# A change to a kernel

A Trainium2 kernel in Tile. Each change is traced through the code before it is run; then its result is given, and at the end why.

## The inputs

From the reference program:

~~~python
D_MODEL = 1024
BATCH = 1
SEQ = 256
DEPTH = 2
HEAD_DIM = 64
N_Q_HEADS = 8
N_KV_HEADS = 2
Q_PER_KV = N_Q_HEADS // N_KV_HEADS
ATTN_WIDTH = N_Q_HEADS * HEAD_DIM
KV_WIDTH = N_KV_HEADS * HEAD_DIM
N_BRANCH = 3
SSM_WIDTH = D_MODEL - ATTN_WIDTH
SSM_GROUP = 16
N_SSM_GROUPS = SSM_WIDTH // SSM_GROUP
SSM_STATE = 64
MIX_WIDTH = ATTN_WIDTH + SSM_WIDTH
PROJ_WIDTH = ATTN_WIDTH + 6 * KV_WIDTH + N_BRANCH * N_Q_HEADS + SSM_WIDTH
CMP_LEN = 32
CMP_STRIDE = 16
SLC_LEN = 64
N_SEL = 16
WINDOW = 512
Q_BLOCK = 128
DT_MIN = 1e-3
DT_MAX = 1e-1
D_FF = 2816
N_EXPERTS = 8
TOP_K = 2
N_DENSE = (DEPTH + 1) // 2
N_MOE = DEPTH // 2
DEEPNORM_ALPHA = (2.0 * DEPTH) ** 0.25
DEEPNORM_BETA = (8.0 * DEPTH) ** -0.25
LN_EPS = 1e-5
RMS_EPS = 1e-6
kernel_name = 'hybrid_nsa_s5_moe_deepnorm_block'
~~~

The reference program's inputs, by name, type and shape:

~~~text
x: float32 [1, 256, 1024]
c: float32 [1, 1024]
w_in: float32 [2, 1024, 1816]
cmp_pos_k: float32 [2, 32, 64]
cmp_pos_v: float32 [2, 32, 64]
cmp_w1_k: float32 [2, 32, 64, 64]
cmp_w2_k: float32 [2, 64, 64]
cmp_w1_v: float32 [2, 32, 64, 64]
cmp_w2_v: float32 [2, 64, 64]
ssm_a_re: float32 [2, 32, 64]
ssm_a_im: float32 [2, 32, 64]
ssm_log_dt: float32 [2, 32]
ssm_b_re: float32 [2, 32, 64, 16]
ssm_b_im: float32 [2, 32, 64, 16]
ssm_c_re: float32 [2, 32, 16, 64]
ssm_c_im: float32 [2, 32, 16, 64]
ssm_d: float32 [2, 32, 16]
ssm_w_glu: float32 [2, 512, 512]
norm_attn: float32 [2, 512]
norm_ssm: float32 [2, 512]
w_out: float32 [2, 1024, 1024]
ada_w: float32 [2, 1024, 6144]
ada_b: float32 [2, 6144]
ln_g: float32 [2, 2, 1024]
ln_b: float32 [2, 2, 1024]
ffn_w_gate: float32 [1, 1024, 2816]
ffn_w_up: float32 [1, 1024, 2816]
ffn_w_down: float32 [1, 2816, 1024]
moe_router: float32 [1, 1024, 8]
moe_w_gate: float32 [1, 8, 1024, 2816]
moe_w_up: float32 [1, 8, 1024, 2816]
moe_w_down: float32 [1, 8, 2816, 1024]
~~~

## The kernel

This version passes the check below. Parts that the changes do not touch are left out, as marked.

~~~python
import math
from contextlib import ExitStack
import concourse.bass as bass
import concourse.tile as tile
from concourse import mybir
from concourse.masks import make_identity
F32 = mybir.dt.float32
F32R = mybir.dt.float32r
BF = mybir.dt.bfloat16
I32 = mybir.dt.int32
U32 = mybir.dt.uint32
AF = mybir.ActivationFunctionType
OP = mybir.AluOpType
# ... lines 14 to 16 left out
KT = 8
SEQ = 256
NT = 2
DEPTH = 2
ALPHA = (2.0 * DEPTH) ** 0.25
D_FF = 2816
NB = D_FF // 256
NEXP = 8
LN_EPS = 1e-5
RMS_EPS = 1e-6
NEG = -1.0e30
# ... lines 28 to 37 stand in the diff
TAPS = {}
class Trunk:
    def __init__(self, tc, ctx, io):
        self.tc, self.nc, self.ctx, self.io = tc, tc.nc, ctx, io
        self.cp = ctx.enter_context(tc.tile_pool(name="const", bufs=1))
        self.rawp = ctx.enter_context(tc.tile_pool(name="raw", bufs=4))
        self.act = ctx.enter_context(tc.tile_pool(name="act", bufs=1))
        self.ps = ctx.enter_context(tc.tile_pool(name="ps", bufs=1, space=PSUM))
# ... lines 46 to 49 left out
    def bank(self, tag="B"):
        return self.ps.tile([128, 512], F32, tag=tag, name="bank" + tag, bufs={"A": 2, "B": 3, "C": 2, "D": 1}[tag])
# ... lines 52 to 63 left out
    def split(self, src, dst_view=None, m=512, into=None):
        nc = self.nc
        H, L = into or (self.mx.tile([128, self.wide], F32R, tag=n, name=n, bufs=self.nhl)[:, :m] for n in "HL")
        if dst_view is None and len(src.shape) == 3:
# ... lines 68 to 70 left out
        nc.scalar.activation(Hv, src, AF.Copy)
# ... lines 72 to 78 left out
    def consts(self):
        nc, cp = self.nc, self.cp
        self.ident = cp.tile([128, 128], F32, name="ident")
        make_identity(nc, self.ident)
        self.identb = cp.tile([128, 128], BF, name="identb")
        nc.vector.tensor_copy(self.identb, self.ident)
        self.ones = cp.tile([128, 128], F32, name="ones")
        nc.vector.memset(self.ones, 1.0)
        self.mhalf = cp.tile([128, 1], F32, name="mhalf")
        nc.vector.memset(self.mhalf, -0.5)
        stage = self.mx.tile([128, 8, 128], F32, tag="qT", name="stage", bufs=1)
        self.stage = stage
        zz = stage[:, 6, :]
        nc.vector.memset(zz, 0.0)
        cm = stage[:, 7, :]
        nc.gpsimd.affine_select(out=cm, in_=zz, compare_op=OP.is_ge, fill=NEG,
                                base=0, pattern=[[-1, 128]], channel_multiplier=1)
        self.cmask = cp.tile([128, 2, 128], BF, name="cmask")
        for i in range(2):
            nc.vector.tensor_copy(self.cmask[:, i, :], cm)
        self.kmask = cp.tile([128, NT, 16], F32, name="kmask")
        for tt in range(NT):
            nc.gpsimd.affine_select(out=self.kmask[:, tt, :], in_=zz[:, 0:16], compare_op=OP.is_ge,
                                    fill=NEG, base=128 * tt - 31, pattern=[[-16, 16]],
                                    channel_multiplier=1)
        self.bm = cp.tile([128, 8], F32, name="bm")
        nc.vector.tensor_reduce(self.bm, self.ident.rearrange("p (h n) -> p h n", h=8),
                                axis=AX.X, op=OP.add)
    def params(self):
        nc, cp, io = self.nc, self.cp, self.io
        self.mod = [cp.tile([128, 48], F32, name=f"mod{l}") for l in range(DEPTH)]
# ... lines 110 to 114 left out
        first = self.ada_unit(0, 0, 0)
        ldt = cp.tile([16, 2, 2], F32, name="ldt")
# ... lines 117 to 121 left out
        self.early = [first, self.ada_unit(0, 0, 1)]
# ... lines 123 to 132 left out
        self.mod = [cp.tile([128, 48], F32, name=f"mod{l}") for l in range(DEPTH)]
        pt = self.bank("C")
        nc.tensor.transpose(pt[:, :8], stc, self.ident[:8, :8])
        cc = cp.tile([128, 8], F32, name="cc")
        nc.vector.tensor_copy(cc, pt[:, :8])
        th = cp.tile([128, 8], F32, name="cth")
        nc.scalar.activation(th, cc, AF.Tanh, scale=0.5)
        nc.vector.tensor_scalar(th, th, 0.5, 0.5, op0=OP.mult, op1=OP.add)
        self.cpad = cp.tile([128, 8, 32], F32, name="cpad")
        nc.vector.memset(self.cpad, 0.0)
        nc.vector.tensor_mul(self.cpad[:, :, 0], cc, th)
        pt = self.bank("C")
        nc.tensor.transpose(pt[:, :96], stb, self.ident[:96, :96])
        self.adab = cp.tile([128, 96], F32, name="adab")
        nc.vector.tensor_copy(self.adab, pt[:, :96])
        v = self.adab.rearrange("p (l a s k) -> p l a s k", l=2, a=2, s=3)
        for l in range(DEPTH):
            nc.vector.tensor_scalar(v[:, l, :, 1:3, :], v[:, l, :, 1:3, :], 1.0, None, op0=OP.add)
        yield
        self.par = cp.tile([128, 3, DEPTH, 16], F32, name="par")
        for l in range(DEPTH):
            nc.vector.tensor_copy(stg[0:16, l].rearrange("q (e p) -> q e p", e=2),
                                  ldt[:, l].unsqueeze(2).to_broadcast([16, 2, 64]))
            pt = self.bank("C")
# ... lines 157 to 163 left out
        for l in range(DEPTH):
            pt = self.bank("C")
            nc.tensor.transpose(pt[:, :92], stg[:92, l], self.ident[:92, :92])
            pc = cp.tile([128, 44], F32, name=f"pcol{l}")
            nc.vector.tensor_copy(pc, pt[:, 48:92])
            nc.vector.tensor_scalar(pc[:, 36:40], pc[:, 36:40], 0.25, None, op0=OP.mult)
            self.pcol.append(pc)
        pt = self.bank("C")
        nc.tensor.transpose(pt[:, :64], stn, self.ident[:64, :64])
        self.lnc = cp.tile([128, 2, 4, 8], F32, name="lnc")
# ... lines 174 to 178 left out
    def ada(self, l, ds, early=()):
        nc = self.nc
        pt = self.bank("D")
        for k in range(KT):
            t = early[k] if k < len(early) else self.ada_unit(l, ds, k)
            for q in range(4):
                nc.tensor.matmul(pt[32 * q:32 * q + 32, :], self.cpad[:, k, :], t[:, 512 * q:512 * q + 512],
                                 start=(k == 0), stop=(k == KT - 1))
            yield
        sb = self.mx.tile([128, 512], F32, tag="asb", name="asb", bufs=1)
        nc.scalar.activation(sb, pt, AF.Copy)
# ... lines 190 to 196 left out
    def ada_v(self, l, units):
        nc = self.nc
        for u in units:
            t = self.raw().rearrange("p (k n) -> p k n", k=KT)
            nc.sync.dma_start(t, self.io["ada_w"][l][:, 256 * u:256 * u + 256].rearrange("(k p) n -> p k n", p=128))
            acc = self.mx.tile([128, 256], F32, tag="asb", name="acc", bufs=1)
            for k in range(KT):
                c = self.cpad[:, k, 0:1]
                if k == 0:
                    nc.vector.tensor_scalar(acc, t[:, k], c, None, op0=OP.mult)
                else:
                    nc.vector.scalar_tensor_tensor(acc, t[:, k], c, acc, op0=OP.mult, op1=OP.add)
            pt = self.bank("D")
            for i in range(2):
                nc.tensor.matmul(pt[:, i:i + 1], acc[:, 128 * i:128 * i + 128], self.ones[:, 0:1], start=True, stop=True)
            c = slice(2 * u, 2 * u + 2)
            nc.vector.tensor_add(self.mod[l][:, c], pt[:, 0:2], self.adab[:, 48 * l + 2 * u:48 * l + 2 * u + 2])
            yield
    def gate_row(self, l, i, g=None):
        nc = self.nc
        g = self.act.tile([128, D], F32, tag="grow", name="grow") if g is None else g
        for hf in range(2):
            pt = self.bank("D")
            for q in range(4):
                col = 24 * i + 16 + 4 * hf + q
# ... lines 222 to 224 left out
            nc.scalar.activation(g[:, 512 * hf:512 * hf + 512], pt, AF.Copy)
        return g
    def ab_cols(self, l, i):
# ... lines 228 to 233 left out
        A = self.act.tile([128, 8], F32, tag="colA", name="colA", bufs=2)
        B = self.act.tile([128, 8], F32, tag="colB", name="colB", bufs=2)
        nc.vector.tensor_mul(A, self.lnc[:, 0, n, :], sc)
        nc.vector.tensor_mul(B, self.lnc[:, 1, n, :], sc)
        nc.vector.tensor_add(B, B, sh)
        return A, B
    def modulate(self, z, A, B, keep=None):
        nc = self.nc
        if keep is None:
            HL = self.act.tile([128, 2, KT, SEQ], F32R, tag="hHL", name="hHL")
            H, L = HL[:, 0], HL[:, 1]
        for k2 in range(KT // 2):
# ... lines 246 to 250 left out
            if keep is None:
                h = self.t2([128, 2, SEQ])
            else:
                h = keep[:, 2 * k2:2 * k2 + 2, :]
            for a in range(2):
                k = 2 * k2 + a
                src = pt[:, 256 * a:256 * a + 256]
                if a == 0:
                    nc.scalar.activation(h[:, a, :], src, AF.Identity, bias=B[:, k:k + 1], scale=A[:, k:k + 1])
                else:
                    nc.vector.tensor_scalar(h[:, a, :], src, A[:, k:k + 1], B[:, k:k + 1], op0=OP.mult, op1=OP.add)
            if keep is None:
                Hv = H[:, 2 * k2:2 * k2 + 2, :]
                nc.scalar.activation(Hv, h, AF.Copy)
                nc.vector.tensor_sub(L[:, 2 * k2:2 * k2 + 2, :], h, Hv.bitcast(F32))
        return None if keep is not None else (H, L)
    def ln_rows(self, l, i, t=None):
        nc = self.nc
        t = self.raw() if t is None else t
# ... lines 270 to 273 left out
    def residual_norm(self, x, banks, grow, tt):
        nc = self.nc
        st = self.act.tile([128, 2, 6], F32, tag="st", name="st", bufs=2)
        for hf in range(2):
            xs = x[:, tt, 512 * hf:512 * hf + 512]
            t = self.t2([128, 512])
            nc.vector.tensor_mul(t, banks[hf], grow[:, 512 * hf:512 * hf + 512])
            nc.vector.scalar_tensor_tensor(xs, xs, ALPHA, t, op0=OP.mult, op1=OP.add)
            nc.vector.bn_stats(st[:, hf, :], xs)
        self.normalize(x[:, tt, :], st)
    def moments(self, st):
        nc = self.nc
        mv = self.act.tile([128, 2], F32, tag="mv", name="mv", bufs=2)
        nc.vector.bn_aggr(mv, st)
# ... lines 288 to 292 left out
    def normalize(self, xs, st):
        mean, rs = self.moments(st)
# ... lines 295 to 297 left out
        for tt in range(NT):
            nc.gpsimd.tensor_mul(x[:, tt, :], x[:, tt, :], g)
            nc.gpsimd.tensor_add(x[:, tt, :], x[:, tt, :], b)
    def open_mix(self, mx):
        nc = self.nc
        self.mx = mx
# ... lines 304 to 314 left out
        self.kz = mx.tile([128, 2, 2, SEQ], F32, name="kz")
    def clear_mix(self):
        for t in (self.CAr, self.CAi, self.Tp):
            t = t.rearrange("p q d x -> p q (d x)") if len(t.shape) == 4 else t
            self.nc.scalar.activation(t, self.ones[:, 0:1].unsqueeze(2).to_broadcast(list(t.shape)), AF.Copy, scale=0.0)
        for t in (self.Dk, self.kcz, self.kcs, self.kz):
            self.nc.gpsimd.memset(t, 0.0)
    def t2(self, shape, dt=F32):
        return self.mx.tile(shape, dt, tag="t2", name="t2", bufs=self.nt2)
    def e2(self, shape, dt=F32):
        return self.mx.tile(shape, dt, tag="e2", name="e2", bufs=2)
# ... lines 326 to 339 left out
    def ssm_small(self):
        nc, cp = self.nc, self.cp
        v = nc.vector
        tmp = [self.mx.tile([128, 224], F32, tag="t2", name="t2", bufs=5) for _ in range(5)]
        ld, ar, ai = (self.par[:, m].rearrange("p l q -> p (l q)") for m in range(3))
        self.pw = self.mx.tile([128, 2, 5, 32], F32, name="pw")
# ... lines 346 to 380 left out
        pr = [self.pw[:, 0, d, :] for d in range(5)]
        pi = [self.pw[:, 1, d, :] for d in range(5)]
# ... lines 383 to 393 left out
        v.tensor_scalar(self.npwi, self.pw[:, 1], -1.0, None, op0=OP.mult)
# ... lines 395 to 423 left out
        return self.mx.tile(shape, F32, tag="sl", name="sl", bufs=3)
    def ssm_load(self, l, dma, dma_c):
# ... lines 426 to 428 left out
        for ri, n in enumerate(("ssm_b_re", "ssm_b_im")):
            dma(b[:, ri], io[n][l].rearrange("(q e) p h -> (e p) q h", e=2))
        for ri, n in enumerate(("ssm_c_re", "ssm_c_im")):
            dma_c(c[:, ri], io[n][l].rearrange("(b g) h p -> (g h) b p", b=4))
        return b, c
    def ssm_tables(self, l, b, c, tag):
# ... lines 435 to 437 left out
        pt = self.bank(tag)
# ... lines 439 to 446 left out
        nc.scalar.activation(ct.rearrange("p r q x -> p (r q x)"), pt, AF.Copy)
        CAr, CAi = self.CAr, self.CAi
        for e in range(2):
            pp = slice(64 * e, 64 * e + 64)
            cc = slice(16 * e, 16 * e + 16)
# ... lines 452 to 456 left out
        for gi in range(4):
            yield
            sl = slice(4 * gi, 4 * gi + 4)
            ls = slice(16 * l + 4 * gi, 16 * l + 4 * gi + 4)
            def wide(ap, axis):
                return ap.unsqueeze(axis).to_broadcast([128, 4, 4, 16])
            def prods(e, xr, ar, xi, ai):
                t = [self.mx.tile([128, 4, 4, 16], F32, tag="%s%d" % ("vg"[e is g], i), name="tp", bufs=1)
# ... lines 465 to 491 left out
            for a in range(2):
                pw = self.bank(tag)
# ... lines 494 to 511 left out
        for hf, e in enumerate((self.nc.gpsimd, self.nc.vector)):
# ... lines 513 to 551 left out
    def ssm_scan(self, l, uT):
        nc, mx = self.nc, self.mx
        v, g = nc.vector, nc.gpsimd
        mm = nc.tensor.matmul
        U = mx.tile([128, 16, 64], F32, tag="U", name="U", bufs=1)
# ... lines 557 to 681 left out
        self.nc.scalar.activation(H, src, AF.Identity, scale=col)
        self.nc.vector.scalar_tensor_tensor(L, src, col, H.bitcast(F32), op0=OP.mult, op1=OP.subtract)
# ... lines 684 to 695 left out
    def compress(self, l, kvb, w1r, w2, hd):
        nc, mx = self.nc, self.mx
# ... lines 698 to 700 left out
        nc.scalar.activation(kcs[:, :, 0:256], kvb.rearrange("p (x t) -> p x t", x=2), AF.Copy)
# ... lines 702 to 741 left out
    def cmp_probs(self, qT, gates):
        nc, mx = self.nc, self.mx
        v = nc.vector
        pt = self.bank("A")
        for j in range(4):
            nc.tensor.matmul(pt[32 * j:32 * j + 32, :256], self.kcz, qT[:, j, :], start=True, stop=True)
        st = mx.tile([128, SEQ], F32, tag="cs", name="cst", bufs=2)
        v.tensor_copy(st, pt[:, :256])
        pt = self.bank("A")
        for tt in range(NT):
            nc.tensor.transpose(pt[:, 128 * tt:128 * tt + 128], st[:, 128 * tt:128 * tt + 128], self.ident)
# ... lines 753 to 765 left out
        for tt in range(NT):
# ... lines 767 to 769 left out
        pt = self.bank("A")
        for tt in range(NT):
            nc.tensor.transpose(pt[:, 128 * tt:128 * tt + 128], s[:, tt].rearrange("p h n -> p (h n)"), self.ident)
        pc = mx.tile([128, SEQ], F32, tag="cs", name="pcT", bufs=2)
        nc.scalar.activation(pc, pt[:, :256], AF.Copy)
        return pc
    def attention(self, l, qT, vs, gates, pc, vb, oH, oL):
        nc, mx = self.nc, self.mx
# ... lines 778 to 780 left out
        for tt in range(NT):
            nk = 128 * (tt + 1)
            ts = slice(128 * tt, 128 * tt + 128)
            O = self.bank("A").rearrange("p (j q) -> p j q", j=4)
            for kv in range(2):
# ... lines 786 to 789 left out
                for j in range(4):
                    sp = self.bank().rearrange("p (b n) -> p b n", b=2)[:, :, :nk]
                    mm(sp, qT[:, j, ts], self.kz[:, kv, :, :nk], start=True, stop=False)
                    mm(sp[:, :, nk - 128:], self.identb, self.cmask, start=False, stop=True)
# ... lines 794 to 805 left out
                for b in range(2):
                    for kt in range(tt + 1):
# ... lines 808 to 814 left out
                        else:
                            nc.scalar.activation(ptS, pt, AF.Copy)
                        mm(ov.rearrange("p j q -> p (j q)"), vs[:, kt, b, 64 * kv:64 * kv + 64], ptS,
                           start=(b == 0 and kt == 0), stop=False)
                for j in range(4):
                    mm(ov[:, j, :], vb[:, 2 * j + kv, :], pc[:, ts], start=False, stop=(j == 3))
            sq = self.t2([128, 4, 128])
# ... lines 822 to 824 left out
            rs.append(self.rms_scale(ss[:, 0:1]))
            for j in range(4):
                self.scaled_split(oH[:, j, ts], oL[:, j, ts], O[:, j, :], self.pcol[l][:, 32 + j:33 + j])
        return rs
    def mixer(self, l, x, after=None):
        nc, mx, io = self.nc, self.mx, self.io
        v = nc.vector
        w_in = io["w_in"][l].rearrange("(k p) n -> p k n", p=128)
        A, B = self.ab_cols(l, 0)
        hH, hL = self.modulate(x, A, B)
# ... lines 835 to 839 left out
        done = [0]
        def ada(n):
            while done[0] < n:
                next(todo)
                done[0] += 1
            if n == 16:
                next(todo, None)
# ... lines 847 to 850 left out
        uT = mx.tile([128, 4, SEQ], F32, tag="uT", name="uT", bufs=1)
        for i in range(2):
            t = unit(1304 + 256 * i)
            pt = self.proj_T(t, hH, hL)
            nc.scalar.activation(uT[:, 2 * i:2 * i + 2, :].rearrange("p a t -> p (a t)"), pt, AF.Copy)
# ... lines 856 to 862 left out
        for xi, n in enumerate(("cmp_w1_k", "cmp_w1_v")):
# ... lines 864 to 875 left out
        nc.scalar.activation(self.kz[0:64, 0], kb[0:64], AF.Copy)
# ... lines 877 to 882 left out
        vbk = [self.bank() for _ in range(NT)]
        for k2 in range(4):
            H, L = self.split(t[:, 2 * k2:2 * k2 + 2, :])
            for a in range(2):
                k = 2 * k2 + a
                for tt in range(NT):
                    ts = slice(128 * tt, 128 * tt + 128)
                    self.mm3(vbk[tt][:, :256], hH[:, k, ts], hL[:, k, ts], H[:, 256 * a:256 * a + 256],
                             L[:, 256 * a:256 * a + 256], k == 0, k == KT - 1)
        for tt in range(NT):
            nc.scalar.activation(vs[:, tt].rearrange("p b d -> p (b d)"), vbk[tt][:, :256], AF.Copy)
        t = mx.tile([128, KT, 24], F32, tag="wg", name="wg", bufs=1)
        nc.gpsimd.dma_start(t, w_in[:, :, 1280:1304])
        H, L = self.split(t, lambda z: z.rearrange("p (k n) -> p k n", k=KT), KT * 24)
        gp = self.bank()
        for k in range(KT):
            self.mm3(gp[:24, :256], H[:, 24 * k:24 * k + 24], L[:, 24 * k:24 * k + 24], hH[:, k, :], hL[:, k, :],
                     k == 0, k == KT - 1)
        gT = mx.tile([24, SEQ], F32, tag="gT", name="gT", bufs=1)
        v.tensor_copy(gT, gp[:24, :256])
        gp = self.bank()
        for tt in range(NT):
# ... lines 905 to 910 left out
        qT = mx.tile([128, 4, SEQ], F32, tag="qT", name="qT", bufs=1)
        wq = w_in[:, :, 0:512].rearrange("p k (e j d) -> p k e (j d)", e=2, j=4)
        for i in range(2):
# ... lines 914 to 917 left out
            nc.scalar.activation(qT[:, 2 * i:2 * i + 2, :].rearrange("p a t -> p (a t)"), pt, AF.Copy, scale=0.125)
        ada(11)
        wgl = self.load_kn(io["ssm_w_glu"][l], 4, 512)
        oHL = self.act.tile([128, 2, KT, SEQ], F32R, tag="hHL", name="oHL")
# ... lines 922 to 930 left out
        for hf in range(2):
            c = slice(512 * hf, 512 * hf + 512)
            t = self.raw().rearrange("p (k n) -> p k n", k=4)
            nc.sync.dma_start(t, w[512:1024, c].rearrange("(k p) n -> p k n", p=128))
            bk = self.out_proj(t, oH[:, 4:8], oL[:, 4:8], "C")
            for tt in range(NT):
                y = self.t2([128, 512])
# ... lines 938 to 940 left out
        st = [self.act.tile([128, 2, 6], F32, tag="st", name="st", bufs=2) for _ in range(NT)]
        for hf in range(2):
            c = slice(512 * hf, 512 * hf + 512)
# ... lines 944 to 946 left out
            bk = self.out_proj(t, oH[:, 0:4], oL[:, 0:4], "AC"[hf], hf == 1)
            for tt in range(NT):
                y = self.t2([128, 512])
                v.scalar_tensor_tensor(y, bk[tt], rs_a[tt], grow[:, c], op0=OP.mult, op1=OP.mult)
                v.tensor_add(x[:, tt, c], x[:, tt, c], y)
                v.bn_stats(st[tt][:, hf, :], x[:, tt, c])
        for tt in range(NT):
            self.normalize(x[:, tt, :], st[tt])
    def out_proj(self, t, oH, oL, tag, last=False):
        bk = [self.bank(tag) for _ in range(NT)]
        order = [(k, tt) for k in range(4) for tt in range(NT)]
        if last:
            order.sort(key=lambda z: z[1])
        hl = {}
        for k, tt in order:
            if k not in hl:
                hl[k] = self.split(t[:, k, :])
            ts = slice(128 * tt, 128 * tt + 128)
            self.mm3(bk[tt], oH[:, k, ts], oL[:, k, ts], *hl[k], k == 0, k == 3)
        return bk
    def ffn(self, l, x, fillers, after):
        nc, io = self.nc, self.io
        A, B = self.ab_cols(l, 1)
        hH, hL = self.modulate(x, A, B)
        after()
        wg, wu, wd = (io[n][l // 2] for n in ("ffn_w_gate", "ffn_w_up", "ffn_w_down"))
        bk = [[self.bank("A") for _ in range(2)], [self.bank("C") for _ in range(2)]]
        def up(b):
            out = []
            for w in (wg, wu):
                t = self.raw().rearrange("p (k n) -> p k n", k=8)
                nc.sync.dma_start(t, w[:, 256 * b:256 * b + 256].rearrange("(k p) n -> p k n", p=128))
                out.append(self.proj_T(t, hH, hL))
            s = self.t2([128, 512])
            nc.scalar.activation(s, out[0], AF.Silu)
            nc.vector.tensor_mul(s, s, out[1])
            aa = self.mx.tile([128, 2, 2, SEQ], F32R, tag="uT" if b % 2 else "U", name="aHL", bufs=1)
            aH, aL = aa[:, 0], aa[:, 1]
            nc.scalar.activation(aH.rearrange("p a t -> p (a t)"), s, AF.Copy)
            nc.vector.tensor_sub(aL.rearrange("p a t -> p (a t)"), s, aH.bitcast(F32).rearrange("p a t -> p (a t)"))
            return aH, aL
        def down(b, a_):
            aH, aL = a_
            t = self.raw().rearrange("p (k n) -> p k n", k=2)
            nc.sync.dma_start(t, wd[256 * b:256 * b + 256, :].rearrange("(k p) n -> p k n", p=128))
            order = [(i, tt, hf) for i in range(2) for tt in range(NT) for hf in range(2)]
            if b == NB - 1:
                order.sort(key=lambda z: (z[1], z[2], z[0]))
            hl = {}
            for i, tt, hf in order:
                if (i, hf) not in hl:
                    hl[i, hf] = self.split(t[:, i, 512 * hf:512 * hf + 512])
                ts = slice(128 * tt, 128 * tt + 128)
                self.mm3(bk[tt][hf], aH[:, i, ts], aL[:, i, ts], *hl[i, hf],
                         b == 0 and i == 0, b == NB - 1 and i == 1)
        prev = None
        for b in range(NB):
            cur = up(b)
            if prev is not None:
                down(b - 1, prev)
            prev = cur
            fillers(b)
        down(NB - 1, prev)
        return bk
    def open_moe(self, mo):
        self.mx = mo
        self.nt2 = 2
        self.wide, self.nhl = 1024, NHL
        self.unit = 0
# ... lines 1016 to 1024 stand in the diff
        nc.gpsimd.iota(self.iota, pattern=[[1, 256]], base=0, channel_multiplier=0,
                       allow_small_or_imprecise_dtypes=True)
        self.onesb = cp.tile([128, 128], BF, name="onesb")
        nc.vector.memset(self.onesb, 1.0)
        self.tri = cp.tile([128, 128], BF, name="tri")
        nc.gpsimd.affine_select(out=self.tri, in_=self.onesb, compare_op=OP.is_gt, fill=0.0,
                                base=0, pattern=[[1, 128]], channel_multiplier=-1)
        self.rw = cp.tile([128, KT, 8], F32, name="rw")
        nc.gpsimd.dma_start(self.rw, self.io["moe_router"][0].rearrange("(k p) e -> p k e", p=128))
        self.half2 = cp.tile([128, 64], F32, name="half2")
# ... lines 1035 to 1041 stand in the diff
        v = nc.vector
        def small(shape, name, dt=F32):
            return mx.tile(shape, dt, tag=name, name=name, bufs=1)
        A, B = self.ab_cols(l, 1)
        h = mx.tile([128, KT, SEQ], F32, tag="xH", name="h32", bufs=1)
        self.modulate(x, A, B, keep=h)
        pt = self.bank()
        for k in range(KT):
            for tt in range(NT):
                nc.tensor.matmul(pt[:, 8 * tt:8 * tt + 8], h[:, k, 128 * tt:128 * tt + 128], self.rw[:, k, :],
                                 start=(k == 0 and tt == 0), stop=(k == KT - 1 and tt == NT - 1))
# ... lines 1053 to 1059 left out
        for tt in range(NT):
# ... lines 1061 to 1067 left out
        M = small([128, NT, 8], "M", BF)
        v.tensor_add(M, eq[:, 0], eq[:, 1])
        pt = self.bank()
        for tt in range(NT):
            nc.tensor.matmul(pt[:, 16:24], self.onesb, M[:, tt, :], start=(tt == 0), stop=(tt == 1))
        for tt in range(NT):
# ... lines 1074 to 1095 left out
        v.tensor_tensor(ok, sk.unsqueeze(1).to_broadcast([128, npl, 8]), self.caps, op=OP.is_le)
        fit = small([128, npl], "fit")
        v.tensor_reduce(fit, ok, axis=AX.X, op=OP.min)
        plan = small([128, 1], "plan")
        v.memset(plan, float(npl))
        for i in range(npl - 1, -1, -1):
            d = small([128, 1], "pland")
            v.tensor_scalar(d, plan, -1.0, float(i), op0=OP.mult, op1=OP.add)
            v.scalar_tensor_tensor(plan, d, fit[:, i:i + 1], plan, op0=OP.mult, op1=OP.add)
        self.plan = small([128, 1], "plani", U32)
        v.tensor_copy(self.plan, plan)
# ... lines 1107 to 1133 left out
    def moe_up_unit(self, w, b):
        t = self.moe_raw().rearrange("p (k n) -> p k n", k=8)
        self.nc.sync.dma_start(t, w[:, :, 256 * b:256 * b + 256].rearrange("o (k p) n -> p (o k) n", p=128))
        return t
    def moe_down_unit(self, w, b):
        t = self.moe_raw().rearrange("p (k n) -> p k n", k=2)
        self.nc.sync.dma_start(t, w[:, 256 * b:256 * b + 256, :].rearrange("o (k p) n -> p (o k) n", p=128))
        return t
    def weights(self, e):
        return [self.io[n][0, bass.ds(e, 1)] for n in ("moe_w_gate", "moe_w_up", "moe_w_down")]
    def prefetch(self, n):
        wg, wu, _ = self.weights(0)
        for i in range(len(self.ready), len(self.ready) + n):
            self.ready["gu"[i % 2], i // 2] = self.moe_up_unit((wg, wu)[i % 2], i // 2)
    def gather(self, wanted, xH, xL, out, pos=None):
        nc, mx = self.nc, self.mx
# ... lines 1150 to 1152 left out
        tiles = []
        for place, o, w, ch in wanted:
            col = [self.pos[:, tt, place:place + 1] if pos is None else pos[tt] for tt in range(NT)]
            for tt in range(NT):
                self.sel = v.tensor_scalar(sel[:, tt, n:n + w], self.iota[:, o:o + w], col[tt], None, op0=OP.is_equal)
            tiles.append((n, w, ch))
# ... lines 1159 to 1163 left out
        for k2 in range(KT // 2):
# ... lines 1165 to 1174 left out
            h = self.t2([128, 2, 256])
            for a in range(2):
                k = 2 * k2 + a
                src = pt[:, 256 * a:256 * a + n]
                A, B = self.mA[:, k:k + 1], self.mB[:, k:k + 1]
                if a and pos is not None:
                    v.tensor_scalar(h[:, a, 0:n], src, A, B, op0=OP.mult, op1=OP.add)
                else:
                    nc.scalar.activation(h[:, a, 0:n], src, AF.Identity, bias=B, scale=A)
            ks = slice(2 * k2, 2 * k2 + 2)
            for s, w, ch in tiles:
                c = self.chunks[ch[0]]
                Hv = c[:, ks, 0:w]
                Lv = self.chunks[ch[1]][:, ks, :] if w == 128 else c[:, ks, 64:128]
                nc.scalar.activation(Hv, h[:, :, s:s + w], AF.Copy)
                v.tensor_sub(Lv, h[:, :, s:s + w], Hv.bitcast(F32))
        yield
        for s, w, ch in tiles:
            pt = self.bank()
            for tt in range(NT):
                for r in range(128 // w):
                    nc.tensor.matmul(pt[w * r:w * r + w, 128 * tt:128 * tt + 128],
                                     sel[:, tt, s:s + w].bitcast(F32), self.ident, start=True, stop=True)
            t = mx.tile([128, SEQ], F32R, tag="selT", name="selT", bufs=7)
            nc.scalar.activation(t, pt[:, :256], AF.Copy)
            out.append((w, ch, t))
    def up_split(self, r, pre=None):
        n = self.wide // 256
        if pre:
# ... lines 1204 to 1212 stand in the diff
                k = n * i0 + a
                c = slice(256 * a, 256 * a + 256)
                for (w, ch, _), g in zip(tiles, gu):
                    for i in range(2):
                        o = g[:, 256 * i:256 * i + 256]
                        st, sp = k == 0 and i == 0, k == KT - 1 and i == 1
                        x1 = self.chunks[ch[0]][:, k, :]
                        mm(o, x1, hl[i][0][:, c], start=st, stop=False)
                        mm(o, x1, hl[i][1][:, c], start=False, stop=sp and w == 64)
                    if w == 128:
                        for i in range(2):
                            mm(g[:, 256 * i:256 * i + 256], self.chunks[ch[1]][:, k, :], hl[i][0][:, c],
                               start=False, stop=k == KT - 1 and i == 1)
        return gu
    def glu(self, tiles, gu, ab):
        nc = self.nc
        v = nc.vector
        for n, ((w, _, _), g) in enumerate(zip(tiles, gu)):
            if w == 128:
                t = ab[n][:, 0:256]
                nc.scalar.activation(t, g[:, 0:256], AF.Silu)
                v.tensor_mul(t, t, g[:, 256:512])
            else:
                t = ab[n][:, 0:128]
                gs = self.t2([128, 512])
                nc.scalar.activation(gs, g, AF.Copy)
                pt = self.bank("D")
                for i in range(4):
                    nc.tensor.matmul(pt[:, 64 * i:64 * i + 64], gs[:, 128 * i:128 * i + 128], self.half2,
                                     start=(i == 0), stop=(i == 3))
                nc.scalar.activation(t, pt[:, 0:128], AF.Silu)
                v.tensor_mul(t, t, pt[:, 128:256])
    def turn(self, tiles, ab):
# ... lines 1246 to 1252 stand in the diff
                    nc.tensor.transpose(pt[:, 128 * i:128 * i + 128], ab[n][:, 128 * i:128 * i + 128], self.ident)
                src = pt[:, :256].rearrange("p (i n) -> p i n", i=2)
# ... lines 1255 to 1261 stand in the diff
        return out
    def down(self, tiles, aa, t, Y, first, last):
        mm = self.nc.tensor.matmul
        for i in range(2):
            if self.wide == 1024:
                H, L = self.split(t[:, i, :], m=D)
            for hf in range(2):
                if self.wide == 1024:
                    wH, wL = H[:, 512 * hf:512 * hf + 512], L[:, 512 * hf:512 * hf + 512]
                else:
                    wH, wL = self.split(t[:, i, 512 * hf:512 * hf + 512])
                st, sp = first and i == 0, last and i == 1
                for (w, _, _), a, y in zip(tiles, aa, Y):
                    a1 = a[:, i, 0:128]
                    mm(y[hf], a1, wH, start=st, stop=False)
                    mm(y[hf], a1, wL, start=False, stop=sp and w == 64)
                    if w == 128:
                        mm(y[hf], a[:, i, 128:256], wH, start=False, stop=sp)
    def scatter(self, place, tiles, Y, acc, first, end=None):
# ... lines 1281 to 1314 stand in the diff
                batches.append([])
            batches[-1] += cut(place, cap)
        batches = [b for b in batches if b]
        tiles = {p0: list(got)}
        waiting = []
        def start(force=False):
            if waiting or not batches:
                return
            need = sum(w // 64 for _, _, w in batches[0])
            if need > len(free):
                assert not force
                return
            batch = [(p, o, w, [free.pop(0) for _ in range(w // 64)]) for p, o, w in batches.pop(0)]
            out = []
            waiting.append((self.gather(batch, xH, xL, out), batch, out))
        def step(whole=False):
            while waiting:
                it, batch, out = waiting[0]
                if next(it, 0) == 0:
                    waiting.pop()
                    for (p, _, _, _), t in zip(batch, out):
# ... lines 1336 to 1406 stand in the diff
        g, bb = self.ln_rows(l, 0, self.moe_raw())
        xg = self.moe_raw().rearrange("p (t d) -> p t d", t=NT)
        self.ready = {}
        self.prefetch(len(self.ring) - 2)
        for tt, e in enumerate((v, p)):
# ... lines 1412 to 1414 left out
        next(route)
# ... lines 1416 to 1418 left out
        for tt, e in enumerate((v, p)):
            nc.scalar.activation(xH[:, tt], xg[:, tt], AF.Copy)
            e.tensor_sub(xL[:, tt], xg[:, tt], xH[:, tt].bitcast(F32))
        self.prefetch(2)
        got = []
        first = self.gather([(7, 0, 128, (0, 1))], xH, xL, got, [self.pos_e[:, tt, 0:1] for tt in range(NT)])
        next(first)
        next(route)
# ... lines 1427 to 1437 stand in the diff
        def settle():
            for tt in range(NT):
                v.tensor_mul(acc[:, tt], acc[:, tt], gr)
                for z in (xH, xL):
                    v.scalar_tensor_tensor(acc[:, tt], z[:, tt].bitcast(F32), ALPHA, acc[:, tt], op0=OP.mult, op1=OP.add)
        unit = self.unit
        for a in tc.Switch(plan, len(PLANS)):
            self.unit = unit
            self.experts(PLANS[a], who, xH, xL, got, acc, pre, lambda: self.gate_row(l, 1, gr), settle, (gr, st))
            g, bb = self.ln_rows(l, 1, self.moe_raw())
        self.tap("acc", acc)
        for tt in range(NT):
            mean, rs = self.moments(st[tt])
            for hf in range(2):
                c = slice(512 * hf, 512 * hf + 512)
# ... lines 1453 to 1456 left out
    def run(self, out):
        nc, tc, io = self.nc, self.tc, self.io
        v = nc.vector
        with tc.tile_pool(name="mix", bufs=1) as mx:
# ... lines 1461 to 1463 left out
            next(params)
            x = self.act.tile([128, NT, D], F32, tag="x", name="x")
            for i, _ in enumerate(self.ada(0, 0, self.early)):
                if i == 2:
                    nc.sync.dma_start(x, io["x"][0].rearrange("(a p) d -> p a d", p=128))
            next(params)
            self.ssm_small()
            def tables():
                self.clear_mix()
                for _ in self.ssm_tables(0, *self.bc, "C"):
                    pass
                for _ in params:
# ... lines 1476 to 1487 left out
            def fill(bk):
                if 2 <= bk < 10:
                    next(ada1, None)
                if bk == NB - 2:
                    grow.append(self.gate_row(0, 1))
                if bk == 0:
                    self.bc = self.ssm_load(1, nc.sync.dma_start, nc.sync.dma_start)
                if bk >= 0:
                    next(tables1, None)
            y = self.ffn(0, x, fill, lambda: self.gain_bias(x, g, bb))
            gr = grow[0]
            g, bb = self.ln_rows(0, 1)
            for tt in range(NT):
                self.residual_norm(x, y[tt], gr, tt)
# ... lines 1502 to 1504 left out
        with tc.tile_pool(name="moe", bufs=1) as mo:
            self.open_moe(mo)
            self.moe(1, x, out)
def body(tc, *args):
    io = dict(zip(_INS, args))
# ... lines 1510 to 1516 left out
def kernel(**inputs):
# ... lines 1518 to 1524 left out
    for name in _INS:
        a = _np.ascontiguousarray(inputs[name])
        arrays[f"in_{name}_dram"] = a
        args.append(nc.dram_tensor(f"in_{name}_dram", a.shape, _mybir.dt.from_np(a.dtype), kind="ExternalInput").ap())
    for i, (shape, dtype) in enumerate(_OUTS):
        dt = _mybir.dt.from_np(_np.dtype(dtype))
        args.append(nc.dram_tensor(f"out_{i}_dram", shape, dt, kind="ExternalOutput").ap())
# ... lines 1532 to 1535 left out
~~~

## The check

Each version is built for the chip and then run in the instruction-level simulator with its race detector on. The run must end, and the outputs must be finite and agree with the reference within bounds. A version can fail by a data race, a semaphore race, a deadlock, NaN or inf, wrong values, a read of memory that it has not written, or a refusal by the build. The simulator fills memory that was never written with NaN and refuses most reads of bytes that still belong to an earlier tile. Tile gives a tile its slot at its first write; tiles of one tag take their slots in the order in which the code first writes them, while other ready work may be reordered; a deadlock over slots is found when the kernel is built. The race detector takes semaphore waits and drains, with what follows from them, as order. Queue order serves between TensorE's matmuls and transposes, except in the row-tile case below; on another engine it does not order a compute instruction's write after an earlier compute instruction's read, whatever the distance. It also counts as data races, when nothing orders them, two engines on one PSUM bank and 32-partition quadrant, reads included; two matmuls from different row tiles of one tiling mode into one bank and quadrant; and two Pool instructions in which different Q7 cores both read or both write the same 16 partitions, the cores being counted from each operand's start partition. A wait on an engine's compute instruction covers its earlier compute instructions. Most reads of SBUF or PSUM bytes last written under another tensor's name are refused, padding included.

## Change 1, to the kernel above

~~~diff
--- before.py
+++ after.py
@@ -28,10 +28,14 @@
 GELU_C = math.sqrt(2.0 / math.pi)
 MAGIC = 12582912.0
 PLANS = [
-    [(7, 128), (6, 64), (0, 192), (5, 64), (1, 192), (4, 64), (2, 128), (3, 64)],
-    [(7, 128), (0, 128), (1, 128), (2, 128), (3, 128), (4, 128), (5, 128), (6, 128)],
-    [(7, 256), (6, 64), (0, 192), (5, 64), (1, 128), (4, 64), (2, 64), (3, 64)],
-    [(7, 256), (0, 256), (1, 256), (2, 192), (3, 128), (4, 128), (5, 128), (6, 128)],
+    [([(7, 128)], []), ([(6, 64)], [7]), ([(0, 192), (5, 64)], [6]), ([(4, 64)], [0, 5]),
+     ([(1, 192), (3, 64)], [4]), ([(2, 128)], [1, 3]), ([], [2])],
+    [([(7, 128)], []), ([(0, 128)], [7]), ([(1, 128)], [0]), ([(2, 128)], [1]), ([(3, 128)], [2]),
+     ([(4, 128)], [3]), ([(5, 128)], [4]), ([(6, 128)], [5]), ([], [6])],
+    [([(7, 256)], [7]), ([(6, 64)], []), ([(0, 192), (5, 64)], [6]), ([(4, 64)], [0, 5]),
+     ([(1, 128), (3, 64)], [4]), ([(2, 64)], [1, 3]), ([], [2])],
+    [([(7, 256)], [7]), ([(0, 256)], [0]), ([(1, 256)], [1]), ([(2, 192)], []), ([(3, 128)], [2]),
+     ([(4, 128)], [3]), ([(5, 128)], [4]), ([(6, 128)], [5]), ([], [6])],
 ]
 RING = 3
 NHL = 5
@@ -1016,9 +1020,9 @@
         self.ring = [self.raw() for _ in range(4)]
         self.ring += [mo.tile([128, 2048], F32, name="ring%d" % i) for i in range(RING)]
         c = self.act.tile([128, 4, KT, 128], F32R, tag="hHL", name="xg")
-        d = mo.tile([128, 3, KT, 128], F32R, name="xg2")
-        self.chunks = [c[:, i] for i in range(4)] + [d[:, i] for i in range(3)]
-        self.abuf = [mo.tile([128, 384], F32, name="ab%d" % i) for i in range(NB)]
+        d = mo.tile([128, 2, KT, 128], F32R, name="xg2")
+        self.chunks = [c[:, i] for i in range(4)] + [d[:, i] for i in range(2)]
+        self.abuf = [mo.tile([128, 512], F32, name="ab%d" % i) for i in range(NB)]
     def moe_consts(self):
         nc, cp = self.nc, self.cp
         self.iota = cp.tile([128, 256], F32, name="iota")
@@ -1035,7 +1039,7 @@
         nc.vector.tensor_add(self.half2, self.ident[:, 0:64], self.ident[:, 64:128])
         self.caps = cp.tile([128, len(PLANS) - 1, 8], F32, name="caps")
         for i, plan in enumerate(PLANS[:-1]):
-            for place, cap in plan:
+            for place, cap in (item for ups, _ in plan for item in ups):
                 nc.vector.memset(self.caps[:, i, place:place + 1], 8.0 * cap + 7.5)
     def route(self, x, l):
         nc, mx = self.nc, self.mx
@@ -1204,9 +1208,9 @@
             yield pre
         for k0 in range(n if pre else 0, KT, n):
             yield [self.split(t[:, k0:k0 + n, :], m=self.wide) for t in r]
-    def up(self, tiles, r):
+    def up(self, tiles, r, tag="B"):
         mm = self.nc.tensor.matmul
-        gu = [self.bank() for _ in tiles]
+        gu = [self.bank(tag) for _ in tiles]
         n = self.wide // 256
         for i0, hl in enumerate(r):
             for a in range(n):
@@ -1246,7 +1250,8 @@
         nc = self.nc
         out = []
         for n, (w, _, _) in enumerate(tiles):
-            aa = self.mx.tile([128, 2, 256], F32R, tag="eHL", name="eHL", bufs=3)
+            tag = "eHL" if w == 128 else "eHLs"
+            aa = self.mx.tile([128, 2, 2 * w], F32R, tag=tag, name=tag, bufs=3 if w == 128 else 4)
             if w == 128:
                 pt = self.bank("D")
                 for i in range(2):
@@ -1255,7 +1260,7 @@
                 av = aa.rearrange("p i (r n) -> p r i n", r=2)
             else:
                 src = ab[n][:, 0:128].rearrange("p (i n) -> p i n", i=2)
-                av = aa[:, :, 0:128].rearrange("p i (r n) -> p r i n", r=2)
+                av = aa.rearrange("p i (r n) -> p r i n", r=2)
             nc.scalar.activation(av[:, 0], src, AF.Copy)
             nc.vector.tensor_sub(av[:, 1], src, av[:, 0].bitcast(F32))
             out.append(aa)
@@ -1281,34 +1286,39 @@
         nc, mx = self.nc, self.mx
         v = nc.vector
         last = len(tiles) - 1
-        for hf in range(2):
-            c = slice(512 * hf, 512 * hf + 512)
-            pts = [self.bank() for _ in range(NT)]
+        for qr in range(4):
+            c = slice(256 * qr, 256 * qr + 256)
+            pt = self.bank()
             for n, ((w, _, sT), y) in enumerate(zip(tiles, Y)):
-                yy = mx.tile([128, 2, 512], F32R, tag="yy", name="yy", bufs=1)
-                nc.scalar.activation(yy[:, 0], y[hf], AF.Copy)
-                v.tensor_sub(yy[:, 1], y[hf], yy[:, 0].bitcast(F32))
+                yq = y[qr // 2][:, 256 * (qr % 2):256 * (qr % 2) + 256]
+                yy = mx.tile([128, 2, 256], F32R, tag="yy", name="yy", bufs=2)
+                nc.scalar.activation(yy[:, 0], yq, AF.Copy)
+                v.tensor_sub(yy[:, 1], yq, yy[:, 0].bitcast(F32))
                 for tt in range(NT):
                     for i in range(2):
-                        nc.tensor.matmul(pts[tt], sT[:, 128 * tt:128 * tt + 128], yy[:, i],
-                                         start=(n == 0 and i == 0), stop=(n == last and i == 1))
+                        nc.tensor.matmul(pt[:, 256 * tt:256 * tt + 256], sT[:, 128 * tt:128 * tt + 128], yy[:, i],
+                                         start=(n == 0 and i == 0 and tt == 0),
+                                         stop=(n == last and i == 1 and tt == NT - 1))
             for tt in range(NT):
                 gc = self.gate[:, tt, place:place + 1]
+                z, a = pt[:, 256 * tt:256 * tt + 256], acc[:, tt, c]
                 if end is not None:
                     gr, st = end
-                    t = self.t2([128, 512])
-                    v.scalar_tensor_tensor(t, pts[tt], gc, gr[:, c], op0=OP.mult, op1=OP.mult)
-                    v.tensor_add(acc[:, tt, c], acc[:, tt, c], t)
-                    v.bn_stats(st[tt][:, hf, :], acc[:, tt, c])
+                    t = self.t2([128, 512])[:, 0:256]
+                    v.scalar_tensor_tensor(t, z, gc, gr[:, c], op0=OP.mult, op1=OP.mult)
+                    v.tensor_add(a, a, t)
+                    v.bn_stats(st[tt][:, qr, :], a)
                 elif first:
-                    v.tensor_scalar(acc[:, tt, c], pts[tt], gc, None, op0=OP.mult)
+                    v.tensor_scalar(a, z, gc, None, op0=OP.mult)
                 else:
-                    v.scalar_tensor_tensor(acc[:, tt, c], pts[tt], gc, acc[:, tt, c], op0=OP.mult, op1=OP.add)
+                    v.scalar_tensor_tensor(a, z, gc, a, op0=OP.mult, op1=OP.add)
     def experts(self, plan, who, xH, xL, got, acc, pre, aside, settle, end):
         def cut(place, cap):
             return [(place, o, 128 if cap - o >= 128 else 64) for o in range(0, cap, 128)]
         free = [i for i in range(len(self.chunks)) if i not in got[0][1]]
-        (p0, cap0), rest = plan[0], plan[1:]
+        items = [item for ups, _ in plan for item in ups]
+        caps = dict(items)
+        (p0, cap0), rest = items[0], items[1:]
         batches = [[p for p in cut(p0, cap0)[1:]]]
         for place, cap in rest:
             if sum(w for _, _, w in batches[-1]) + cap > 256:
@@ -1336,71 +1346,74 @@
                         tiles.setdefault(p, []).append(t)
                 if not whole:
                     return
-        def complete(i):
-            while len(tiles.get(plan[i][0], [])) < len(cut(*plan[i])):
+        def complete(place):
+            while len(tiles.get(place, [])) < len(cut(place, caps[place])):
                 start(True)
                 step(True)
-        def banks(ts):
-            return [[self.bank("AC"[n]) for _ in range(2)] for n in range(len(ts))]
-        def up(b, w, ts, ready):
-            r = [ready[k, b] if (k, b) in ready else self.moe_up_unit(ww, b) for k, ww in zip("gu", w)]
-            return lambda: self.up(ts, self.up_split(r, pre if ready and b == 0 and plan[0][1] == 128 else None))
-        def both(cur, prev, ready, first, end=None):
-            if prev is not None:
-                pplace, ptiles, pw = prev
-                Y = banks(ptiles)
+        where = {}
+        def room(place, downs):
+            n = sum(2 * w for _, _, w in cut(place, caps[place]))
+            held = [(a, a + m) for q, (a, m) in where.items() if q not in downs]
+            a = next(a for a in range(0, 513 - n, 128) if all(a + n <= lo or a >= hi for lo, hi in held))
+            where[place] = (a, n)
+        def parts(place, b):
+            a, out = where[place][0], []
+            for w, _, _ in tiles[place]:
+                out.append(self.abuf[b][:, a:a + 2 * w])
+                a += 2 * w
+            return out
+        def turned(places, b):
+            return {q: self.turn(tiles[q], old[q][b]) for q in places}
+        done = 0
+        old = {}
+        for i, (ups, downs) in enumerate(plan):
+            if not ups:
+                settle()
+            for place, _ in ups:
+                complete(place)
+            start()
+            ups = [place for place, _ in ups]
+            before = [q for q in downs if q not in ups]
+            for place in ups:
+                room(place, before)
+                old[place] = [parts(place, b) for b in range(NB)]
+            for q in before:
+                del where[q]
+            w = {q: self.weights(who[q]) for q in ups + before}
+            tags = iter("ACB")
+            Y = {q: [[self.bank(tag) for _ in range(2)] for _, tag in zip(tiles[q], tags)] for q in downs}
+            free_tags = list(tags)
+            nxt = {}
             for b in range(NB):
-                if cur is not None:
-                    _, ctiles, w = cur
-                    upb = up(b, w, ctiles, ready)
-                if prev is not None:
-                    d = self.moe_down_unit(pw[2], b)
-                    aa = self.turn(ptiles, [self.abuf[b][:, 256 * n:] for n in range(len(ptiles))])
-                if cur is not None:
-                    gu = upb()
-                if prev is not None:
-                    self.down(ptiles, aa, d, Y, b == 0, b == NB - 1)
-                if cur is not None:
-                    self.glu(ctiles, gu, [self.abuf[b][:, 256 * n:] for n in range(len(ctiles))])
+                cur = turned(before, 0) if b == 0 else nxt
+                nxt = {}
+                for n, q in enumerate(ups):
+                    r = [self.ready[k, b] if i == 0 and (k, b) in self.ready else self.moe_up_unit(ww, b)
+                         for k, ww in zip("gu", w[q])]
+                    gu = self.up(tiles[q], self.up_split(r, pre if i == 0 and b == 0 and caps[q] == 128 else None),
+                                 "C" if n and "C" in free_tags else "B")
+                    self.glu(tiles[q], gu, old[q][b])
+                    if n == 0 and b < NB - 1:
+                        nxt = turned(before, b + 1)
+                for q in downs:
+                    d = self.moe_down_unit(w[q][2], b)
+                    aa = cur[q] if q in cur else self.turn(tiles[q], old[q][b])
+                    self.down(tiles[q], aa, d, Y[q], b == 0, b == NB - 1)
+                if not ups and b < NB - 1:
+                    nxt = turned(before, b + 1)
                 if b:
                     step()
-            if prev is not None:
-                self.scatter(pplace, ptiles, Y, acc, first, end)
-        def alone(cur, ready, first):
-            place, ctiles, w = cur
-            Y = banks(ctiles)
-            for b in range(NB):
-                upb = up(b, w, ctiles, ready)
-                ab = [self.abuf[(b + n) % NB] for n in range(len(ctiles))]
-                self.glu(ctiles, upb(), ab)
-                d = self.moe_down_unit(w[2], b)
-                self.down(ctiles, self.turn(ctiles, ab), d, Y, b == 0, b == NB - 1)
-            self.scatter(place, ctiles, Y, acc, first)
-        prev = None
-        done = 0
-        for i, (place, cap) in enumerate(plan):
-            complete(i)
-            start()
-            cur = (place, tiles[place], self.weights(who[place]))
-            ready = self.ready if i == 0 else {}
-            if cap > 192:
-                if prev is not None:
-                    both(None, prev, {}, done == 0)
-                    done += 1
-                alone(cur, ready, done == 0)
+            for n, q in enumerate(reversed(downs)):
+                self.scatter(q, tiles[q], Y[q], acc, done == 0, None if ups else end)
                 done += 1
-                prev = None
-            else:
-                both(cur, prev, ready, done == 0)
-                done += prev is not None
-                prev = cur
             step(True)
-            for _, ch, _ in cur[1]:
-                free.extend(ch)
+            for q in ups:
+                for _, ch, _ in tiles[q]:
+                    free.extend(ch)
+                if q in downs:
+                    del where[q]
             if i == 2:
                 aside()
-        settle()
-        both(None, prev, {}, False, end)
     def moe(self, l, x, out):
         nc, mx, tc = self.nc, self.mx, self.tc
         v, p = nc.vector, nc.gpsimd
@@ -1427,11 +1440,11 @@
         for _ in first:
             pass
         with tc.issue_after(self.routed.ins):
-            c = [t.rearrange("p k n -> p (k n)") for t in self.chunks[3:7]]
+            c = [t.rearrange("p k n -> p (k n)") for t in self.chunks[2:6]]
             pre = [self.split(self.ready[k, 0][:, 0:4, :], into=c[2 * i:2 * i + 2]) for i, k in enumerate("gu")]
         acc = x
         gr = self.act.tile([128, D], F32, tag="grow", name="grow")
-        st = [self.act.tile([128, 2, 6], F32, tag="st", name="st", bufs=2) for _ in range(NT)]
+        st = [self.act.tile([128, 4, 6], F32, tag="st4", name="st4", bufs=2) for _ in range(NT)]
         plan = nc.values_load(self.plan[0:1, 0:1], min_val=0, max_val=len(PLANS) - 1)
         who = [nc.values_load(self.order[0:1, r:r + 1], engines=[mybir.EngineType.SP], min_val=0, max_val=7)
                for r in range(7)] + [0]
~~~

### Trace

1. Hunks in order.
   - PLANS becomes steps of (ups, downs).
   - `xg2` goes from 3 to 2 chunks, so chunks are 0..5. `abuf` widens from 384 to 512 columns in 11 tiles.
   - The caps loop is flattened.
   - `up` takes a bank tag.
   - `turn` splits tag `eHL` (bufs 3, [128,2,256]) from `eHLs` (bufs 4, [128,2,128]).
   - `scatter` works in quarters with one bank per quarter; `yy` is halved with bufs 2, and `st` has four records.
   - `experts` is rewritten around `room`, `parts` and `turned`.
   - `pre` lands in chunks 2..5. `st4` is a new tag in `act`.

2. Space per partition. `xg2` loses 8*128*4 = 4096 B. `abuf` gains 11*128*4 = 5632 B. `eHL` was 3*2048 and stays so; `eHLs` adds 4*1024 = 4096 B. `yy` was 2*512*4 = 4096 B at bufs 1 and is now 2*2048 = 4096 B. `st4` adds 2*96 B. The net growth is near 5.7 KiB. The pool total rests on tiles left out, so it cannot be formed, and a refusal for space stays an open risk.

3. `room` for plan 0, in columns of 512.
   - Step 0 puts place 7 (n=256) at a=0.
   - Step 1: ups 6 (n=128), before=[7]. `held` excludes 7, so 6 also gets a=0, over 7's columns 0:128. Within trip b, `turned(before, 0)` reads old[7][0] before `glu` writes old[6][0]. For b+1, `nxt = turned(before, b + 1)` runs at n==0 after glu of b, before glu of b+1. The overwrite follows the read in program order, so the tracked dependency covers it.
   - Step 2: ups 0 (192: 128+64, n=384) and 5 (n=128), before=[6]. 0 takes 0:384; then 5 is tested against 0, and range(0,385,128) gives a=384. 512 are used.
   - Step 3: up 4 (128), downs 0 and 5, so a=0. Reads of 0's parts precede, as above.
   - Step 4: ups 1 (384) and 3 (128), downs [4]: 0:384 and 384:512.
   - Step 5: up 2 (n=256), downs 1 and 3: 0:256.
   - Step 6: no ups, downs [2].
   All fit.

4. Does a second up in one step overwrite a before place too early? In step 2 at trip b, n=0 writes old[0][b], then turned([6], b+1) is traced, then n=1 writes old[5][b]. Tile 6's block b was turned in trip b-1 into `nxt`, now `cur`. Buffers are per b, so block b+1 is untouched.

5. Plans 2 and 3 with an in-step down. before is empty, so `turned` gives {}, and `cur[q] if q in cur` falls to `self.turn(tiles[q], old[q][b])` after glu. Afterwards `del where[7]`. Plan 3 step 1 (0, 256) and step 2 (1, 256) likewise; step 3 ups 2 (192, n=384) with downs []; step 4 ups 3 (256), downs [2], a=0. Plan 2 step 1 has ups 6 and no downs; step 2 has downs [6]. `where` holds 6 at 0:128 but it is in downs, so 0 takes 0:384. The rest is as plan 0, with 1 at n=256, 3 at 256:384 and 2 at n=128.
   Are all places scattered once? Plan 0: 7,6,0,5,4,1,3,2, eight; plan 2: 7,6,0,5,4,1,3,2; plans 1 and 3 also eight.

6. PSUM tags A2, B3, C2, D1. Plan 0 step 3: downs 0 has two tiles and 5 one; `zip(tiles[q], tags)` puts tiles first, so exhausting tiles consumes no tag. 0 gets A and C, 5 gets B twice. B then has one slot left for `up` (one tile, 4), the gather in `step`, and later scatter's `self.bank()`. Banks A, C, B hold 2+2+2, and D serves `turn` and `glu`. Does a B ring of 3 rotate past the held pair? Slots come from a free pool, so the third circulates: gu(b) is released after glu. It is consumed before the next bank is written.

7. Scatter in that step: `reversed(downs)` takes 5 first. Its quarters take the one free B bank, each waiting on the previous, while Y[5] in B is read by `yy`. After quarter 3 the pair frees. Then 0 reads A and C. No cycle.
   Step 5 has downs [1, 3]: the same with 2 at one tile of up.

8. Step 2: ups 0 (two tiles) and 5; downs [6] uses A. `free_tags` = C, B. Place 0 with n=0 takes tag "B", two banks of three; place 5 takes "C", one of two. Step 4: downs [4] on A, ups 1 two B, 3 on C. Plan 3 step 1: downs [0], two tiles, A and C; up has two B banks, with the third for gathers. That third bank suffices, since gathers are traced in `complete(place)` before the trips or in `step()` after the glu.
   Does the gather use several banks at once? Its body is partly left out; `pt = self.bank()` shows one per use. In step 3 of plan 0 with two B held by Y, one slot is enough for one bank live at a time. Whether a left-out line in `gather` holds two is not visible.

9. First write order of B banks in step 3. Y[5] banks are called before gu, yet first written in `down` after `up` of b=0. The pool counts writes: gu(b=0) is written first, freed by glu, then Y[5]'s two, then gu(1). The next-b `turned` uses D. No slot is awaited by an earlier writer.

10. `turn` buffers. The outputs of `turned(before, b+1)` are written before `down(b)` consumes `cur`. Step 3 holds 0's 128 tile (eHL), 0's 64 tile and 5's (eHLs): cur 2 plus next 2 = 4 of 4 eHLs, and 2 of 3 eHL. Step 5, downs 1 and 3: the same. Plan 3 step 1 turns two 128 tiles without lookahead: 2 of 3. No before place has two 128 tiles: plan 3 step 4's [2] is 128+64, plan 2's [1] is one. So eHL lookahead needs at most 2.
   At b=10, `n == 0 and b < NB - 1` fails and nxt is {}. In step 6, `if not ups` sets nxt after down.

11. The 64 tile: `mm(y, a[:, i, 0:128])` on width 128 is exact. Its view `(r n)` with r=2 gives n=64, matching src of 64.

12. Chunks, six. Place 7 at 128 takes (0,1) by the initial gather, so free=[2,3,4,5]. But `pre` lives in chunks 2..5 until up's first use at step 0, b=0. `start()` for the next batch runs before that up, yet gather is a generator: its first lines run at `step()` for b>=1, after pre is consumed. In `complete(place)` for plan 0 place 7, one tile is present, so nothing is forced. For plan 2 cap 256, `complete` forces the gather into chunks 2,3 before up; `pre` is passed only when caps==128, so its values are not read then.
   How large is `pre`? `self.ready[k,0][:, 0:4, :]` is 4*256 = 1024 columns, and a chunk is 8*128 = 1024.

13. Batch needs, plan 0 (limit 256 summed w). Place 7 leaves an empty list. The batches are then 6 (64) + 0 (192) = 256, needing 4 chunks: free 2..5. Next, 5 (64) + 1 (192), 4 chunks; then 4 (64) + 2 (128) + 3 (64) = 256, 4 chunks.
    Step 0 frees 0,1. Step 1 uses 6, frees one: free = 0,1 and 6's. Step 2 needs place 5: `complete` calls `start(True)` with need 4 and `len(free)` = 3.

14. Is that count right? At the start of step 1, `start()` sees free=[0,1], need 4, returns. After step 1, `free.extend(ch)` for 6 adds one chunk: 3. At step 2, `complete(0)` is met already; `complete(5)` loops to `start(True)`, meeting `need > len(free)` and `assert not force`. The deciding fact is how batches are cut. `if sum(w ...) + cap > 256` is tested on each place in `rest`, and `rest = items[1:]` is in the order 6,0,5,4,1,3,2.

15. Step 13 used the old order. Recounted in the new: 6+0 = 256; then 5 (64) + 4 (64) = 128, +1 (192) = 320 exceeds, so batch [5,4] needs 2 chunks; then [1,3] = 256 needs 4; then [2] needs 2. At step 1 `start()` takes 0,1 for 5 and 4, free=[], gathered during step 1. After it, 6 frees one. Step 2 start: need 4, free 1, returns. After step 2, 0 frees three and 5 one: 5 free. Step 3: `start` takes 4 for 1 and 3, leaving one; 4 then frees one, 2 free. Step 4 starts [2], need 2. The assertion holds.

16. Plan 2: batches [7b], [6,0], [5,4,1] = 256, [3,2] = 128. 7 at cap 256: 2 for 7b, free 2 after. Step 0 `start`: [6,0] needs 4, returns. After step 0 all 6 are free. Step 1 `complete(6)` forces 4, leaving 2; [5,4,1] needs 4, 6 frees one: 3 free. Step 2 `complete(5)` forces `start(True)`: need is 64/64+64/64+128/64 = 1+1+2 = 4 > 3.

17.  Step 16 split the batches wrongly: `batches` starts as [[7b]] with sum 128, and 6 joins it (192). The cuts are [7b,6], [0,5], [4,1,3], [2], needing 3, 4, 4, 1. `complete(7)` takes 3 of 4; after step 0, 5 are free; step 1 takes 4; after step 2, 6 are free; step 3 forces 4 and starts [2]. Plan 3: [7b], [0], [1], [2], [3,4], [5,6] force at 6 free each; [5,6] starts at 4. Plan 1's pairs start whenever 4 are free. The assertion holds in each.

18. `selT` (7 slots): plan 0 step 3 holds 0,0,5,4,1,1,3 = 7, freed by the scatters before [2] is gathered. Plan 2 step 3 is also 7.

19. Scatter's one `start` clears the bank's bits; the tt=1 columns then find clear bits and overwrite, as the Trainium skill's PSUM page states for disjoint columns. `end` goes only to the last single place, after `settle()`; four bn records of 256 are all written.

20. Forecast: a pass is likelier. The riskiest access is `glu` writing over a waiting place's columns, closed by `nxt = turned(before, b + 1)` preceding it. The remaining risk is space.

Verdict before the run: it passes the check (chance of passing: 77 in 100).

### Result

The version deadlocked.

~~~text
DeadlockException: Deadlock detected!
Tile bankB_12056 (needed by I-12065, InstMatmult from kernel.py::1224) is waiting for a slot of tag 'B' of pool 'ps' (bufs=3); all of that tag's slots are held by bankB_11116, bankB_11117, bankB_12047.
Tile selT_12052 (needed by I-12053, InstActivation from kernel.py::1203) is waiting for a slot of tag 'selT' (without tag= or offset=, a tile's tag is its name) of pool 'moe' (bufs=7); all of that tag's slots are held by selT_12038, selT_12045, selT_6921, selT_7572, selT_7579, selT_8550, selT_8557.
Tile H_12179 (needed by I-12181, InstActivation from kernel.py::75) is waiting for a slot of tag 'H' (without tag= or offset=, a tile's tag is its name) of pool 'moe' (bufs=5); all of that tag's slots are held by H_12057, H_12061, H_12081, H_12085, H_12175.
Tile eHLs_12356 (needed by I-12357, InstActivation from kernel.py::1264) is waiting for a slot of tag 'eHLs' (without tag= or offset=, a tile's tag is its name) of pool 'moe' (bufs=4); all of that tag's slots are held by eHLs_12120, eHLs_12123, eHLs_12238, eHLs_12241.
If the tiles on a line above must be live at the same time, raise bufs= for their tag or give some of them another tag.
  line 1545, in kernel: with _tile.TileContext(nc) as tc:
~~~

## Trying a fix

`selT_12052` waits in tag `selT`, 7 slots. Its tile numbers step by 7 within a gather, so in plan 0 they fit 7572 and 7579 for place 0, 8550 and 8557 for 5 and 4, and 12038, 12045, 12052 for 1, 1, 3. The seventh holder, 6921, fits place 7: written by `first` before `tc.Switch` and read in its cases, it evidently stays held. Step 18 left it out; the new batch order makes eight. The third B bank, 12047, waits to be copied into 12052; Y[5] holds 11116 and 11117, so `up` stalls before the scatters that free 0 and 5. The H and eHLs lines follow. Plan 2 step 3 also reaches eight: 7, 0, 0, 5, 4, 1, 3, 2. An eighth slot serves both without altering the plans.

~~~diff
--- before.py
+++ after.py
@@ -1200,5 +1200,5 @@
                     nc.tensor.matmul(pt[w * r:w * r + w, 128 * tt:128 * tt + 128],
                                      sel[:, tt, s:s + w].bitcast(F32), self.ident, start=True, stop=True)
-            t = mx.tile([128, SEQ], F32R, tag="selT", name="selT", bufs=7)
+            t = mx.tile([128, SEQ], F32R, tag="selT", name="selT", bufs=8)
             nc.scalar.activation(t, pt[:, :256], AF.Copy)
             out.append((w, ch, t))
~~~

With eight slots `selT_12052` is written, bank 12047 frees, and `up` goes on to the scatters. Plans 1 and 3 need at most five with place 7 counted. The eHLs need of four is met once `down` moves. The cost is 256 * 4 = 1024 B per partition on top of the growth of about 5.7 KiB, and the pool total is not printed, so a refusal for space is the main risk. Left-out bank uses in `gather` are the other. Chance of passing: 77 in 100.

The patched version was refused by the build.

~~~text
ValueError: Not enough space for pool "moe" with 139.53125 kb per partition, max_allocated=0 in MemoryType.SB. There was 139.34375 kb per partition left
  Pool allocated at kernel.py:1518
  line 1546, in kernel: body(tc, *args)
  line 1523, in body: with ExitStack() as ctx:
~~~

### A second try, on top of the first

The first try's patch fell short: the eighth `selT` slot costs 256 * 4 = 1024 B, and the pool "moe" now asks 139.53125 kb where 139.34375 kb are left, 192 B too much. The refusal comes before a new verdict on the slots. A repair on top of the first try keeps eight `selT` slots and has to give back at least 192 B. Tag `eHL` holds three tiles of 2 * 256 * 4 = 2048 B, but since the change moved 64-wide tiles to `eHLs`, no `before` list has more than one 128-wide tile: `cur` and `nxt` hold one each. Where a place comes down in its own step (7, 0 and 1 at 256), two are turned after `glu` with no lookahead, and `down` frees both. Two slots suffice; `eHLs` needs all its four, and `abuf` its 512 columns.

~~~diff
--- before.py
+++ after.py
@@ -1252,5 +1252,5 @@
         for n, (w, _, _) in enumerate(tiles):
             tag = "eHL" if w == 128 else "eHLs"
-            aa = self.mx.tile([128, 2, 2 * w], F32R, tag=tag, name=tag, bufs=3 if w == 128 else 4)
+            aa = self.mx.tile([128, 2, 2 * w], F32R, tag=tag, name=tag, bufs=2 if w == 128 else 4)
             if w == 128:
                 pt = self.bank("D")
~~~

The pool falls by 2 kb to 137.53125 kb, under 139.34375 kb. With two `eHL` slots, `turned(before, b + 1)` waits for `down` of b-1, traced before `up` of b, so no wait points forward; the D bank held meanwhile is not needed by that `down`. `selT` keeps its eighth slot. The remaining risk is a fault that the deadlock hid: banks in the left-out part of `gather`, a race, or values never yet run. Chance of passing: 80 in 100.

The patched version passed the check.

The run confirms the pair of edits: eight `selT` slots and two `eHL` slots fit the pool, and the slot deadlock is gone. The first try had run eight `selT` slots with three `eHL` slots and was refused for space; two `eHL` slots with seven `selT` slots were not run. The patched version was not run on a chip. The patch cures the fault for the check, with the change kept; it gives up the third `eHL` slot. Gathering 1 and 3 (plan 2: 2) a step later would save the eighth slot, at the price of that overlap.

## Why change 1 failed

A tile's release depends on all its accessors, which is a rule of Tile. `tiles = {p0: list(got)}` puts accessors of that tile, which was written before `tc.Switch`, in the branches of the Switch, so no branch's scatter can free it. Before the change one place was prepared and one drained per step, and plan 0 peaked at exactly seven. The first try's refusal was a fault of that patch, not of the change: a tag costs its slots times its widest tile, and the changed kernel's pool had 832 B to spare against the 1024 B of one more `selT` slot.

On a chip. The build stops while the instructions are being ordered, so no program exists and nothing reaches a chip.

The trace in hindsight. Step 18 went wrong: "plan 0 step 3 holds 0,0,5,4,1,1,3 = 7". The sum is right for tiles made inside the branch, but it takes for granted that the tile written before the Switch was gone. "Plan 2 step 3 is also 7" counts the tile of 2 and leaves out the same shared one.

A count that filled all seven slots exactly called for asking what else was live.

Steps 6 and 8 let the third B bank circulate freely; its emptying depended on a `selT` slot. Step 9 leaves the gather's bank out of its order of B writes, and its "No slot is awaited by an earlier writer" is false for the same reason. Step 20 names space as the only remaining risk, although the `selT` count was wrong. Steps 13 and 16 were miscut, step 14 met its assertion by counting from step 13's cuts, and steps 15 and 17 rightly replaced them. Two slips change nothing: in plan 3 [7b] is forced with 4 chunks free, not 6 as step 17 has it, and in plan 2 the forced gather takes chunks 2, 3 and 4, not only the 2 and 3 of step 12.

Step 2 rightly left space open: the change itself fitted, but an eighth slot alone did not. Step 10 already held the way out, since it found that the lookahead needs at most two `eHL` tiles, and the patched version passed with two.

The earlier kernel reached its peak in plan 0 twice: with 6, 0, 0, 5, 1, 1 and with 5, 1, 1, 4, 2, 3, each plus place 7.

To carry over. When a schedule change raises how many tiles of one tag are live inside a `tc.Switch` branch, count also the tiles written before the Switch that any branch or the code after the Switch still uses, since they hold their slots throughout the Switch; and check that the pool has room for the slots this adds.
